# A change to a kernel

A Trainium2 kernel in raw Bass. Each change is traced through the code before it is run; then its result is given, and at the end why.

## The inputs

From the reference program:

~~~python
D_MODEL = 1024
BATCH = 1
SEQ = 256
DEPTH = 1
HEAD_DIM = 64
N_MOBA_HEADS = 6
N_DIFF_HEADS = 6
N_SB_HEADS = 6
DIFF_QK_DIM = HEAD_DIM // 2
MOBA_BLOCK = 256
MOBA_TOPK = 3
MOBA_Q_CHUNK = 64
Q_BLOCK = 128
D_FF = 2816
N_BRANCH = 3
LN_EPS = 1e-5
SUBLN_EPS = 1e-5
MOBA_W = N_MOBA_HEADS * HEAD_DIM
DIFF_QK_W = N_DIFF_HEADS * 2 * DIFF_QK_DIM
DIFF_V_W = N_DIFF_HEADS * HEAD_DIM
SB_W = N_SB_HEADS * HEAD_DIM
IN_SIZES = (MOBA_W, MOBA_W, MOBA_W, DIFF_QK_W, DIFF_QK_W, DIFF_V_W, SB_W, SB_W, SB_W, N_BRANCH * D_MODEL)
N_IN = 3 * MOBA_W + 2 * DIFF_QK_W + DIFF_V_W + 3 * SB_W + N_BRANCH * D_MODEL
F32 = jnp.float32
DEPTH_2 = 2
N_A_LAYERS = DEPTH_2 // 2
N_B_LAYERS = DEPTH_2 - N_A_LAYERS
CONV_WIDTH = 3
N_HEADS = 16
HEAD_DIM_2 = D_MODEL // N_HEADS
N_KV_GROUPS = 4
HEADS_PER_GROUP = N_HEADS // N_KV_GROUPS
CMP_BLOCK = 32
CMP_STRIDE = 16
CMP_HIDDEN = 4 * HEAD_DIM_2
SEL_BLOCK = 64
N_SELECT = 16
WINDOW = 512
N_KV_SLOTS = 6
QUERY_CHUNK = 32
EPS = 1e-6
def setup_inputs(seed=0):
    out = dict(first_inputs(seed))
    for name, value in second_inputs(seed + 1).items():
        if name != "x":
            out[name + "_2"] = value
    return out
def setup_inputs(seed=0):
    import zlib
    import numpy as np
    out = dict(_drawn_inputs(seed))
    spreads = {}
    factors = {'b_gate': 8.0,
     'diff_lambda': 3.325,
     'diff_subln_g': 8.0,
     'ffn_norm_2': 3.505,
     'kv_norm_2': 8.0,
     'cmp_pos_2': 2.876,
     'cmp_b1_2': 41.066,
     'k_norm_2': 8.0,
     'q_norm_2': 8.0}
    for name, (base, spread) in spreads.items():
        noise = np.random.default_rng([zlib.crc32(name.encode()), seed]).standard_normal(out[name].shape)
        drawn = base * np.exp(spread * noise) if base else spread * noise
        out[name] = __import__('jax').numpy.asarray(drawn.astype(out[name].dtype))
    for name, factor in factors.items():
        out[name] = (out[name] * factor).astype(out[name].dtype)
    return out
~~~

## The kernel

This version passes the check below. Parts that the changes do not touch are left out, as marked.

~~~python
from contextlib import ExitStack
import concourse.bass as bass
from concourse import mybir
F32 = mybir.dt.float32
F32R = mybir.dt.float32r
BF16 = mybir.dt.bfloat16
ALU = mybir.AluOpType
ACT = mybir.ActivationFunctionType
AX = mybir.AxisListType
P = 128
D = 1024
KC = D // P
S = 256
NT = S // P
# ... lines 15 to 45 left out
def two_block_kernel(nc, t, out):
# ... lines 47 to 50 left out
    with ExitStack() as ctx:
# ... lines 52 to 83 left out
        X_PLACES = [(0, 0, bank[4]), (1, 0, bank[5]), (0, 1, bank[6]), (1, 1, bank[7])]
        MERGED_FIRST = [(0, 0, bank[6]), (1, 0, bank[7]), (0, 1, bank[0]), (1, 1, bank[1])]
        qk, v_mix, _, oT_hi, oT_lo, gates, b_gate, prob, probT, far, tmp, o_norm = layer_memory([
# ... lines 87 to 129 left out
        _, hT_hi, hT_lo, silu, h = layer_memory([
# ... lines 131 to 133 left out
        conv_v, conv_a, conv_c, conv_y, _, yT_hi, yT_lo, conv_b = layer_memory([
# ... lines 135 to 142 left out
        loaded_x = [[sem(f"loaded_x{i}_{half}") for half in range(2)] for i in range(NT)]
# ... lines 144 to 178 left out
        merged = sem("merged")
# ... lines 180 to 302 left out
        def normed_at(n, tt, which=None):
# ... lines 304 to 308 left out
        MOBA, DIFF, STICK = range(3)
        QKV = {"q, k of moba": ([(0, 256), (256, 256)], 4, 0), "k of moba, q of diff": ([(512, 256), (1152, 256)], 4, 4),
# ... lines 311 to 314 left out
        TILES = [("v of moba, sb",), ("v of diff",), ("q, k of moba",), ("k of moba, q of diff",), ("q, k of diff",),
                 ("gate", MOBA, 0), ("gate", MOBA, 1), ("q, k of sb",), ("branch", MOBA, 0), ("branch", MOBA, 1),
                 ("k, v of sb",), ("gate", DIFF, 0), ("gate", DIFF, 1), ("branch", DIFF, 0), ("branch", DIFF, 1),
                 ("gate", STICK, 0), ("gate", STICK, 1), ("branch", STICK, 0), ("branch", STICK, 1)]
        MIX_SLABS = [(i, kh) for i, what in enumerate(TILES[:16]) for kh in range(1 if what[0] == "branch" else 2)]
# ... lines 320 to 324 left out
        DIFF_GATED = 14
        MOBA_GATED = MIX_SLABS.index((TILES.index(("gate", MOBA, 1)), 1))
# ... lines 327 to 331 left out
        def summed_at(u):
            return (u - 3) // 2 if u % 2 == 1 and (u - 3) // 2 // BC == DIFF else None
# ... lines 334 to 337 left out
        def pair_of(tile):
            if tile == len(TILES) - 1:
# ... lines 340 to 343 left out
        def ends(d):
            tile, kh = MIX_SLABS[d]
            return tile if kh == 1 or TILES[tile][0] == "branch" else None
        def branch_slab(b, half):
            return MIX_SLABS.index((TILES.index(("branch", b, half)), 0))
        def before(u):
            return u if u // HEADS == DIFF or u == 2 * HEADS else u - 1
# ... lines 351 to 358 left out
        SCORES = [[3, 4, 5], [0, 1, 2]]
# ... lines 360 to 378 left out
        def width_of(k):
            n = max(m for m in range(len(phases)) if first_slab[m] <= k)
            d = k - first_slab[n]
            narrow = phases[n] == MIXER and d < len(MIX_SLABS) and TILES[MIX_SLABS[d][0]][0] in ("v of diff", "branch")
# ... lines 383 to 385 left out
        def _(sp):
# ... lines 387 to 430 left out
            for n, kind in enumerate(phases):
                s0 = first_slab[n]
                if kind == FFN:
                    gate, up, down = ffn_weights(ffn_number[n])
                    def gate_up(j, kh):
                        def pieces(slot):
                            dst = raw[:, slot, :].rearrange("p (k n) -> p k n", k=4)
                            at = slice(256 * j, 256 * (j + 1))
                            return [(dst[:, :, 0:256], half_rows(gate, kh)[:, :, at]),
# ... lines 440 to 460 left out
                elif kind == MIXER:
                    w = t["w_in"][0]
                    for d, (tile, kh) in enumerate(MIX_SLABS):
                        what = TILES[tile]
# ... lines 465 to 468 left out
                        if what[0] == "gate":
                            c0 = GATE0 + what[1] * D + what[2] * 512
                            load(s0 + d, columns(w, kh, [(c0, 256), (c0 + 256, 256)]))
                        elif what[0] == "branch":
                            wb = t[("w_br_moba", "w_br_diff", "w_br_sb")[what[1]]][0]
                            src = wb[:, what[2] * 512:(what[2] + 1) * 512].rearrange("(k p) n -> p k n", p=P)
# ... lines 475 to 478 left out
                        else:
                            spans = QKV[what[0]][0]
                            load(s0 + d, columns(w, kh, spans, sum(c for _, c in spans)))
                    for d in range(KC // 2):
                        load(s0 + 32 + d, rows(t["w_out"][0], 2 * d))
                elif kind == CONV:
# ... lines 485 to 494 left out
                elif kind == KV:
# ... lines 496 to 509 left out
                elif kind == NSA:
# ... lines 511 to 527 left out
        def _(pool):
# ... lines 529 to 595 left out
        def _(act):
# ... lines 597 to 599 left out
                slot, width = k % SLOTS, width_of(k)
                act.wait_ge(arrived[slot], 32 * (k // SLOTS + 1))
                nc.scalar.activation(w_hi[:, slot, 0:width], raw[:, slot, 0:width], ACT.Copy).then_inc(high_ready, 1)
            highs = [0]
            def split_to(k):
                while highs[0] <= k:
                    split(highs[0])
                    highs[0] += 1
            def evacuate_input(index, order=TOKENS_FIRST, first=0):
                for place, (tt, q, src) in enumerate(order, first):
                    act.wait_ge(xT_psum, 4 * index + place + 1)
                    nc.scalar.activation(xT_hi[:, 4 * q:4 * q + 4, tt * P:(tt + 1) * P],
                                         src[:].rearrange("p (k m) -> p k m", k=4), ACT.Copy).then_inc(xT_high, 1)
            def norm(n, tiles=range(NT)):
                if has_rms(n):
                    for tt in tiles:
                        for half in range(2):
                            if phases[n] == KV:
                                act.wait_ge(summed, summed_before(n))
                            elif half == 0:
                                act.wait_ge(row_half, rows_before[n] + tt + 1)
                            elif has_ln(n):
                                act.wait_ge(normed, normed_at(n, tt, LN))
                            else:
                                act.wait_ge(summed, summed_before(n) + tt + 1)
                            at, total = slice(half * 512, (half + 1) * 512), (8, 14)[half] + tt
                            nc.scalar.activation(z_sb[:, tt, at], x_sb[:, tt, at], ACT.Square,
                                                 accum_out=stats[:, total:total + 1]).then_inc(squared, 1)
            def boundary(n):
                split_to(first_slab[n + 1] + 5 - tail(n))
                if n < last:
                    for tt in range(NT):
                        norm(n, [tt])
                        if tt == 1:
                            split_to(first_slab[n + 1] + 3)
                        evacuate_input(inputs_before(n + 1), TOKENS_FIRST[2 * tt:2 * tt + 2], 2 * tt)
                        if tt == 0 and has_ln(n):
                            split_to(first_slab[n + 1] + 3)
            def opening_part(kh, c, chunks, done):
                at = slice(512 * c, 512 * (c + chunks))
                nc.scalar.activation(w_hi[:, kh, at], raw[:, kh, at], ACT.Copy).then_inc(done, 1)
            nc.scalar.preload_act_table_set("silu_and_others")
            evacuate_input(0, X_PLACES[0:1])
            act.wait_ge(first_arrived, 32)
            opening_part(0, 0, 2, first_high)
            act.wait_ge(arrived[0], 32)
            opening_part(0, 2, 1, first_high)
            opening_part(0, 3, 1, high_ready)
            evacuate_input(0, X_PLACES[1:4], 1)
            act.wait_ge(second_arrived, 32)
            opening_part(1, 0, 2, second_high)
            act.wait_ge(arrived[1], 32)
            opening_part(1, 2, 2, high_ready)
            highs[0] = 2
            split_to(LEAD - 1)
            for n, kind in enumerate(phases):
                s0 = first_slab[n]
                if kind == MIXER:
                    def tile_out(tile):
                        what = TILES[tile]
                        if what[0] in QKV:
                            _, blocks, first = QKV[what[0]]
                            act.wait_ge(slab_used, s0 + MIX_SLABS.index((tile, 1)) + 1)
                            if what[0] == "k, v of sb":
                                nc.scalar.activation(v_mix[:, :, 2 * BW:2 * BW + 256], pair_of(tile)[1][:].rearrange("p (t n) -> p t n", t=NT),
                                                     ACT.Copy).then_inc(pair_read[tile % 2], 1)
                            for i in range(blocks // 2):
                                at, src = first + 2 * i, pair_of(tile)[i][:].rearrange("p (k m) -> p k m", k=2)
                                queries = min(2, max(0, 4 * BC + BC - at)) if at >= 4 * BC else 0
                                if 0 < queries < 2:
                                    nc.scalar.activation(qk[:, at:at + queries, :], src[:, 0:queries, :], ACT.Copy, scale=HD ** -0.5)
                                    at, src, queries = at + queries, src[:, queries:, :], 0
                                nc.scalar.activation(qk[:, at:first + 2 * i + 2, :], src, ACT.Copy,
                                                     scale=HD ** -0.5 if queries else 1.0).then_inc(pair_read[tile % 2], 1)
                    def sigmoids(tile):
                        what = TILES[tile]
                        if what[0] == "gate" and what[2] == 1:
# ... lines 677 to 683 stand in the diff
                            act.wait_ge(gate_sum, 4 * b + 2 * half + tt + 1)
                            nc.scalar.activation(g, g, ACT.Sigmoid).then_inc(gated, 1)
                    def logs_of(u):
                        p, z, k = prob[:, u % 2, :], bank[4 + u % 2][:, 0:BW], 3 * (u - 2 * HEADS)
                        act.wait_ge(scored, u + 1)
                        act.wait_ge(probT_psum, before(u))
                        nc.scalar.activation(p, z, ACT.Abs).then_inc(logs, 1)
                        act.wait_ge(logs, k + 1)
                        nc.scalar.activation(p, p, ACT.Exp, scale=-1.0).then_inc(logs, 1)
                        act.wait_ge(logs, k + 2)
                        nc.scalar.activation(p, p, ACT.Ln, bias=1.0).then_inc(logs, 1)
                    def weights_of(u):
                        b = u // HEADS
                        if b == STICK:
                            p = prob[:, u % 2, :]
                            act.wait_ge(score_read, u + 1)
                            nc.scalar.activation(p, p, ACT.Exp).then_inc(prob_ready, 1)
                            return
                        scale = HD ** -0.5 if b == MOBA else DIFF_SCALE
                        act.wait_ge(neg_ready, u + 1)
                        for m in range(1 if b == MOBA else 2):
                            side = u % 2 if b == MOBA else m
                            for i, at in enumerate((ROWS_A, ROWS_B)):
                                c = 2 * m + i
                                ins = nc.scalar.activation(prob[:, side, at], prob[:, side, at], ACT.Exp, scale=scale,
                                                           bias=head_max[:, u % 2, c:c + 1],
                                                           accum_out=head_sum[:, u % 2, c:c + 1])
                        ins.then_inc(exped, 1)
                    def transposed(u):
                        act.wait_ge(probT_psum, u + 1)
                        if u >= 2:
                            act.wait_ge(o_psum, u - 1)
                        nc.scalar.activation(probT[:, u % 2, :], bank[6][:, 0:BW], ACT.Copy).then_inc(probT_ready, 1)
                    def pair_out(p, src):
                        b = p // BC
                        if b > 0:
                            act.wait_ge(slab_used, s0 + branch_slab(b - 1, 1) + 1)
                        nc.scalar.activation(oT_hi[:, p % BC, :], src, ACT.Copy).then_inc(oT_high, 1)
                    def pair_begins(p):
                        act.wait_ge(o_psum, 2 * p + 2)
                        if p // BC != DIFF:
                            pair_out(p, bank[7][:, 0:S])
                            return
                        k = p - BC
                        act.wait_ge(oT_ready, p - 1)
                        nc.scalar.activation(o_of[p % 2], bank[7][:, 0:S], ACT.Copy).then_inc(o_copied, 1)
                        act.wait_ge(o_copied, k + 1)
                        nc.scalar.activation(ms_of[p % 2], o_of[p % 2], ACT.Square).then_inc(o_square, 1)
                    def pair_roots(p):
                        k = p - BC
                        act.wait_ge(o_spread, k + 1)
                        if k > 0:
                            act.wait_ge(o_normed, k)
                        nc.scalar.activation(o_root, ms_of[p % 2], ACT.Ln).then_inc(o_log, 1)
                        act.wait_ge(o_log, k + 1)
                        nc.scalar.activation(o_root, o_root, ACT.Exp, scale=-0.5).then_inc(o_rstd, 1)
                    def tiles(i, leave):
                        for d in ROUND[i]:
                            if ends(d) is not None:
                                leave(ends(d))
                    split_to(s0 + 2 + MIX_LEAD)
                    tile_out(TILES.index(("q, k of moba",)))
                    split_to(s0 + 4 + MIX_LEAD)
                    nc.scalar.preload_act_table_set("natural_log_exp_and_others")
                    weights_of(0)
                    split_to(s0 + 5 + MIX_LEAD)
                    tile_out(TILES.index(("k of moba, q of diff",)))
                    split_to(s0 + 7 + MIX_LEAD)
                    for u in range(3 * HEADS):
                        ended, behind = ended_at(u), normed_pair(u)
                        early = behind is not None and u >= 2 * HEADS
                        if early:
                            act.wait_ge(o_normed, behind - BC + 1)
                            pair_out(behind, o_of[behind % 2])
                        tiles(u + 1, tile_out)
                        transposed(u)
                        if u + 1 == 2 * HEADS:
                            logs_of(u + 1)
                            logs_of(u + 2)
                        if ended is not None and ended // BC == DIFF:
                            pair_begins(ended)
                        if u + 1 < 3 * HEADS:
# ... lines 766 to 771 stand in the diff
                            act.wait_ge(o_normed, LAST_NORM - BC + 1)
                            pair_out(LAST_NORM, o_of[LAST_NORM % 2])
                        if u > 0 and MOBA_GATED in ROUND[u]:
                            split_to(s0 + ROUND[u][-1] + MIX_LEAD)
# ... lines 776 to 784 stand in the diff
                            pair_roots(summed_at(u))
                        tiles(u + 1, sigmoids)
                        if u != 3 * HEADS - 2 and MOBA_GATED not in ROUND[u + 1]:
                            split_to(s0 + ROUND[u + 1][-1] + MIX_LEAD)
                    pair_begins(3 * BC - 1)
                    gate_half(STICK, 0)
                    split_to(s0 + 34)
                    evacuate_input(inputs_before(n) + 1, MERGED_FIRST[0:2])
                    gate_half(STICK, 1)
                    split_to(s0 + 35)
                    evacuate_input(inputs_before(n) + 1, MERGED_FIRST[2:4], 2)
                    boundary(n)
                if kind == CONV:
                    split_to(s0 + 4)
                    for half in range(2):
                        act.wait_ge(slab_used, s0 + 2 * half + 2)
                        for tt in range(NT):
                            nc.scalar.activation(conv_b[:, tt, 512 * half:512 * (half + 1)], bank[2 * half + tt][:], ACT.Copy)\
                                .then_inc(conv_b_ready, 1)
                        split_to(s0 + 5 + 2 * half)
                    for j in range(4):
                        k = s0 + 4 + 2 * j
                        split_to(k + LEAD)
                        act.wait_ge(slab_used, k + 2)
                        if j >= 2:
                            act.wait_ge(conv_v_ready, j - 1)
                        nc.scalar.activation(conv_c[:, j % 2, :], bank[4 * (j % 2)][:], ACT.Copy).then_inc(conv_c_ready, 1)
                        split_to(k + 1 + LEAD)
                        act.wait_ge(conv_y_ready, j + 1)
                        nc.scalar.activation(yT_hi[:, 2 * j:2 * j + 2, :], conv_y[:, j % 2, :].rearrange("p (k m) -> p k m", k=2),
                                             ACT.Copy).then_inc(yT_high, 1)
                    boundary(n)
                if kind == KV:
                    split_to(s0 + 4)
                    act.wait_ge(xc_zero, 1)
                    nc.scalar.activation(tokens_of(xc_hi)[:, :, GROUPS, 0:32:2], cols[:, POS:POS + 32].rearrange("p (a c) -> p a c", a=2),
                                         ACT.Copy).then_inc(xc_high, 1)
                    split_to(s0 + 5)
                    for tt in range(NT):
                        norm(n, [tt])
                    def keys_out(slot, used):
                        v = (v_sel, v_win)[slot]
                        act.wait_ge(slab_used, s0 + used)
                        for tt in range(NT):
                            nc.scalar.activation(key_sq[:, slot, tt, :], bank[2 * slot + tt][:, 0:S], ACT.Square).then_inc(key_squared, 1)
                        for tt in range(NT):
                            nc.scalar.activation(v[:, tt, :], bank[2 * slot + tt][:, S:2 * S], ACT.Copy).then_inc(values_ready, 1)
                    keys_out(0, 2)
                    split_to(s0 + 8)
                    act.wait_ge(slab_used, s0 + 5)
                    for kv in range(2):
                        for gp in range(2):
                            src = bank[4 + kv][HD * gp:HD * (gp + 1), :].rearrange("p (b m) -> p b m", b=2)
                            for on in range(2):
                                nc.scalar.activation(tokens_of(xc_hi)[HD * on:HD * (on + 1), kv, gp:GROUPS:2, 0:S - on], src[:, :, on:S],
                                                     ACT.Copy).then_inc(xc_high, 1)
                    split_to(s0 + 9)
                    keys_out(1, 6)
                    evacuate_input(inputs_before(n + 1), TOKENS_FIRST[0:2])
                    split_to(s0 + 10)
                    def hidden_out(kv):
                        act.wait_ge(slab_used, s0 + 8 + 2 * kv)
                        nc.scalar.activation(hid_row[:, kv, :], bank[6 + kv][0:CMP_ROWS, 0:CMP_HID], ACT.Copy).then_inc(hid_rows, 1)
                    def hidden_gelu(kv):
                        act.wait_ge(bias_ready, kv + 1)
                        for hb in range(2):
                            nc.scalar.activation(hid[:, kv, hb, :], hidden_of(kv, hb)[:, 0:GROUPS * 16], ACT.Gelu_apprx_tanh,
                                                 bias=cmp_bias[:, kv, hb:hb + 1]).then_inc(hid_ready, 1)
                    hidden_out(0)
                    evacuate_input(inputs_before(n + 1), TOKENS_FIRST[2:4], 2)
                    split_to(s0 + 11)
                    hidden_gelu(0)
                    hidden_out(1)
                    split_to(s0 + 12)
                    hidden_gelu(1)
                    split_to(s0 + 13)
                    act.wait_ge(cmp_psum, 1)
                    nc.scalar.activation(kc_sq[:], bank[6][0:GROUPS * 16, 0:HD], ACT.Square, accum_out=kc_ms[:, 0:1]).then_inc(kc_squared, 1)
# ... lines 863 to 966 left out
        def _(dve):
# ... lines 968 to 991 left out
            def add_output(n, tt, factor, y_at):
# ... lines 993 to 995 left out
                for half in range(2):
                    if tt == 1 and n == last and half == 0:
                        dve.wait_ge(last_half, 1)
                    elif tt == 1:
# ... lines 1000 to 1087 left out
            for n, kind in enumerate(phases):
                s0 = first_slab[n]
                if kind == MIXER:
                    def tile_out(tile):
                        what, src = TILES[tile], pair_of(tile)
                        if what[0] in QKV and QKV[what[0]][1] == 0:
                            dve.wait_ge(slab_used, s0 + MIX_SLABS.index((tile, 1)) + 1)
                            for tt in range(NT):
                                if what[0] == "v of moba, sb":
                                    nc.vector.tensor_copy(v_mix[:, tt, 2 * BW + 256:3 * BW], src[tt][:, BW:512])
                                c0 = 0 if what[0] == "v of moba, sb" else BW
                                nc.vector.tensor_copy(v_mix[:, tt, c0:c0 + BW], src[tt][:, 0:BW]).then_inc(pair_read[tile % 2], 1)
                        elif what[0] == "gate":
                            _, b, half = what
# ... lines 1102 to 1104 left out
                            if b > 0:
                                dve.wait_ge(merged, 4 * b)
# ... lines 1107 to 1110 left out
                        elif what[0] == "branch":
                            _, b, half = what
                            at = slice(half * 512, (half + 1) * 512)
                            dve.wait_ge(slab_used, s0 + branch_slab(b, half) + 1)
                            for tt in range(NT):
                                dve.wait_ge(gated, 4 * b + 2 * half + tt + 1)
                                y = z_sb[:, tt, at]
                                if b == MOBA:
                                    nc.vector.tensor_tensor(y, gates[:, tt, at], src[tt][:], ALU.mult).then_inc(merged, 1)
                                else:
                                    dve.wait_ge(merged, 4 * b)
                                    step(nc.vector.tensor_tensor(gates[:, tt, at], gates[:, tt, at], src[tt][:], ALU.mult))
                                    nc.vector.tensor_tensor(y, y, gates[:, tt, at], ALU.add).then_inc(merged, 1)
                            dve.wait_ge(merged, 4 * b + 2 * half + 2)
# ... lines 1125 to 1146 left out
                    def weights_of(u):
# ... lines 1148 to 1163 left out
                        if b == DIFF:
# ... lines 1165 to 1168 left out
                        if b == DIFF:
# ... lines 1170 to 1190 left out
                    diff_branch = TILES.index(("branch", DIFF, 0))
                    def tiles(i):
# ... lines 1193 to 1205 left out
                    for u in range(3 * HEADS):
# ... lines 1207 to 1211 left out
                        tiles(u + 1)
# ... lines 1213 to 1227 left out
                        if u == DIFF_GATED:
                            split_to(s0 + low_of(u, True))
                            tile_out(diff_branch)
                        if ended is not None and ended // BC != DIFF:
# ... lines 1232 to 1241 left out
                    tile_out(TILES.index(("branch", STICK, 0)))
                    split_to(s0 + 34)
                    tile_out(TILES.index(("gate", STICK, 1)))
                    evacuate_input(inputs_before(n) + 1, MERGED_FIRST[0:2])
                    tile_out(TILES.index(("branch", STICK, 1)))
# ... lines 1247 to 1354 left out
                if kind == NSA:
# ... lines 1356 to 1404 left out
                    def weigh(w):
                        pair, rest, branch = w // 4, (w // 2) % 2, 1 + w % 2
# ... lines 1407 to 1409 left out
                        gate = branch_gate[:].rearrange("p t (q g e r c) -> p t q g e r c", q=2, g=2, e=2, c=3)[:, :, pair, :, rest, :, branch]
                        nc.vector.tensor_tensor(sel_coef[:, w % 2, :, :].rearrange("p t (g r) -> p t g r", g=2),
                                                sel_sum[:, w % 2, :, :].rearrange("p t (g r) -> p t g r", g=2), gate, ALU.mult).then_inc(sel_weighed, 1)
# ... lines 1413 to 1470 left out
                    gate = branch_gate[:].rearrange("p t (h c) -> p t h c", c=3)[:, :, :, 0]
                    step(nc.vector.tensor_tensor(total, total, gate, ALU.mult))
# ... lines 1473 to 1569 left out
        def _(pe):
# ... lines 1571 to 1589 left out
            def project(n, s0, slabs, lhs_hi, lhs_lo, ready, second_free=None, behind_first=None):
                def part(d, tiles, known=False, between=None, halves=range(2)):
                    hi, lo = slab_view((s0 + d) % SLOTS, 2, D)
                    each = [(c, slice(tt * P, (tt + 1) * P), slice(half * 512, (half + 1) * 512), Y[tt][half][:])
                            for c in range(2) for tt in tiles for half in halves]
# ... lines 1595 to 1599 left out
                    for i, (c, toks, at, o) in enumerate(each):
                        if between and i == len(each) // 2:
                            between()
# ... lines 1603 to 1621 left out
                for tt in range(NT):
                    for d in range(first, slabs):
                        between = None
                        if tt == 0:
                            ready(d)
                        elif d == slabs - 1 and n < last:
                            between = lambda: next_input(n + 1, 0)
# ... lines 1629 to 1631 left out
                        else:
                            ins = part(d, [tt], tt == 1, between)
                        if tt == 1:
                            ins.then_inc(slab_used, 1)
                        elif d == slabs - 1:
                            ins.then_inc(y_ready, 1)
            def feature_slab(k, kh, banks, blocks):
                hi, lo = slab_view(k % SLOTS, 4, 512)
                pe.wait_ge(high_ready, k + 1)
                for c in range(4):
                    for fb in range(blocks):
                        at, o = slice(fb * P, (fb + 1) * P), banks[fb // 2][:, (fb % 2) * S:(fb % 2 + 1) * S]
# ... lines 1644 to 1647 left out
                for c in range(4):
                    for fb in range(blocks):
                        at, o = slice(fb * P, (fb + 1) * P), banks[fb // 2][:, (fb % 2) * S:(fb % 2 + 1) * S]
# ... lines 1651 to 1660 left out
            def slab_high(k, kh, width, at, dst, shared=False, tiles=range(NT), between=None):
                hi, lo = slab_view(k % SLOTS, 4, width)
                each = [(c, tt, slice(tt * P, (tt + 1) * P)) for c in range(4) for tt in tiles]
                pe.wait_ge(high_ready, k + 1)
                for c, tt, toks in each:
                    nc.tensor.matmul(dst(tt), xT_hi[:, 4 * kh + c, toks], hi[:, c, at], start=kh == 0 and c == 0 and not (shared and tt),
                                     stop=False, skip_group_check=True)
                if between:
                    between()
                for c, tt, toks in each:
                    nc.tensor.matmul(dst(tt), xT_lo[:, 4 * kh + c, toks], hi[:, c, at], start=False, stop=False, skip_group_check=True)
            def slab_low(k, kh, width, at, dst, tiles=range(NT)):
                hi, lo = slab_view(k % SLOTS, 4, width)
                pe.wait_ge(low_ready, k + 1)
                for c in range(4):
                    for tt in tiles:
                        ins = nc.tensor.matmul(dst(tt), xT_hi[:, 4 * kh + c, tt * P:(tt + 1) * P], lo[:, c, at], start=False,
                                               stop=kh == 1 and c == 3, skip_group_check=True)
                return ins
            def token_slab(k, kh, width, at, dst, shared=False, tiles=range(NT), between=None):
                slab_high(k, kh, width, at, dst, shared, tiles, between)
                return slab_low(k, kh, width, at, dst, tiles)
# ... lines 1683 to 1699 left out
            def gates_in(half, kh, tt):
                ins = token_slab(first_slab[CONV_AT] + 2 * half + kh, kh, 512, slice(0, 512), lambda tt: bank[2 * half + tt][:], tiles=[tt])
# ... lines 1702 to 1709 left out
            def x_input(place):
                tt, q, _ = X_PLACES[place]
# ... lines 1712 to 1720 left out
            def second_products():
# ... lines 1722 to 1729 left out
                slab_low(1, 1, 512, slice(0, 512), lambda tt: bank[tt][:]).then_inc(slab_used, 1)
            def busy(count):
                for _ in range(count):
# ... lines 1733 to 1755 left out
            for n, kind in enumerate(phases):
                s0 = first_slab[n]
                if kind == FFN:
                    f = ffn_number[n]
                    def gate_up(j, kh, tiles=range(NT)):
                        ins = token_slab(s0 + 2 * j + kh, kh, 512, slice(0, 512), lambda tt: bank[2 * (j % 2) + tt][:], tiles=tiles)
                        if NT - 1 in tiles:
# ... lines 1763 to 1791 left out
                            gate_up(j, 0)
                            hidden(j - 1)
                            if behind_kv(n) and j == 2:
                                pe.wait_ge(cmp_ready, 2)
                                transpose_keys(1, 6)
                            gate_up(j, 1)
                            return
                        if j == turned + 1:
                            pe.wait_ge(hT_ready, FT * f + j - 1)
                        if j >= turned + 2:
                            pe.wait_ge(up_joined, joined_before[n] + j - turned - 1)
                        if j == 3 and n == 0:
                            pe.wait_ge(cols_ready, 1)
                        if j == 3 and behind_kv(n):
                            pe.wait_ge(keys_ready, 2)
                        features(j, 0)
                        if j == turned:
                            hidden(j - 1)
                        features(j, 1)
                    def first_tiles(j, kh):
                        def work(tt):
                            gate_up(j, kh, [tt])
                            if (j, kh, tt) == (1, 0, 1):
                                hidden(0)
                        return work
                    if n == 0:
                        pe.wait_ge(xT_ready, 4)
                        second_products()
                        tile(1)
                    elif behind_kv(n):
                        for tt in range(NT):
                            pe.wait_ge(xT_ready, 4 * inputs_before(n) + 2 * tt + 2)
                            gate_up(0, 0, [tt])
                        transpose_hidden(1)
                        gate_up(0, 1)
                        compressed()
                        pe.wait_ge(key_normed, 2)
                        tile(1)
                    elif has_ln(n - 1) and has_rms(n - 1):
                        def high(kh, tt, between=None):
                            slab_high(s0 + 2 + kh, kh, 512, slice(0, 512), lambda tt: bank[2 + tt][:], tiles=[tt], between=between)
                        for tt in range(NT):
                            for kh in range(2):
                                pe.wait_ge(xT_ready, 4 * inputs_before(n) + 2 * tt + kh + 1)
                                gate_up(0, kh, [tt])
                            high(0, tt)
                            if tt == 0:
                                high(1, 0, lambda: next_input(n, 1))
                            else:
                                hidden(0)
                                high(1, 1)
                        for kh in range(2):
                            slab_low(s0 + 2 + kh, kh, 512, slice(0, 512), lambda tt: bank[2 + tt][:]).then_inc(slab_used, 1)
                    else:
                        by_token(n, [first_tiles(j, kh) for j in range(2) for kh in range(2)], 2 if not has_ln(n - 1) else 3)
                    def transpose_keys(slot, b):
                        for blk in range(2):
                            for tt in range(NT):
                                o = bank[b][:, blk * S + tt * P:blk * S + (tt + 1) * P]
                                ins = nc.tensor.transpose(o, key_n[:, slot, tt, blk * P:(blk + 1) * P], ident[:])
                        ins.then_inc(keyT_psum, 1)
                    for j in range(1, 3):
                        if j > 1:
                            tile(j)
                        if behind_kv(n) and j == 1:
                            pe.wait_ge(kc_normed, 1)
                            nc.tensor.transpose(bank[6][:, P:P + GROUPS * 16], kc_n[:], ident[0:GROUPS * 16, 0:GROUPS * 16]).then_inc(kcT_psum, 1)
                            pe.wait_ge(cmp_ready, 1)
                            transpose_keys(0, 7)
                        if n == 0 and j == 1:
                            pe.wait_ge(loaded_rows, 16 * 9)
                            nc.tensor.transpose(bank[7][:, 0:ROWS], z_sb[0:ROWS, 0, 0:P], ident[0:ROWS, 0:ROWS]).then_inc(cols_psum, 1)
                    for j in range(3, FT):
                        tile(j)
                    pe.wait_ge(up_joined, joined_before[n] + FT - 1 - token_tiles(n))
                    project(n, s0 + 2 * FT, FC // 2, hT_hi, hT_lo, lambda d: pe.wait_ge(hT_ready, FT * f + d + 1))
                if kind == MIXER:
# ... lines 1869 to 1877 stand in the diff
                            pe.wait_ge(low_ready, k + 1)
                            hi, lo = slab_view(k % SLOTS, BC, 512)
                            for c in range(BC):
                                for tt in range(NT):
                                    toks = slice(tt * P, (tt + 1) * P)
                                    ins = product(banks[tt][:], oT_hi[:, c, toks], oT_lo[:, c, toks], hi[:, c, :], lo[:, c, :],
                                                  c == 0, c == BC - 1)
                        else:
                            spans, blocks, _ = QKV[what[0]]
                            width = sum(c for _, c in spans)
                            if blocks:
                                ins = feature_slab(k, kh, banks, blocks)
                            if blocks == 2:
                                ins = token_slab(k, kh, width, slice(256, 512), lambda tt: banks[1][:, tt * 256:(tt + 1) * 256], True)
                            if blocks == 0:
                                ins = token_slab(k, kh, width, slice(0, width), lambda tt: banks[tt][:, 0:width], tiles=tokens)
                        if NT - 1 in tokens:
                            ins.then_inc(slab_used, 1)
                    def projected(name):
                        tile = TILES.index((name,))
                        pe.wait_ge(pair_read[tile % 2], pair_reads(tile) + 2)
                    def head_rows(u, m=0):
                        b, hd = u // HEADS, u % HEADS
                        rows_at = slice(HD * (hd % 2) + 32 * m, HD * (hd % 2) + 32 * m + (32 if b == DIFF else HD))
                        return qk[rows_at, 2 * BC * b + hd // 2, :], qk[rows_at, 2 * BC * b + BC + hd // 2, :]
                    def two_maps(u):
                        if before(u) > 0:
                            pe.wait_ge(score_read, before(u))
                        for m in range(2):
                            dst, (q, key) = bank[4 + m], head_rows(u, m)
                            nc.tensor.matmul(dst[:, ROWS_A], q[:, 0:P], key[:, 0:P], start=True, stop=True)
                            ins = nc.tensor.matmul(dst[:, ROWS_B], q[:, P:S], key, start=True, stop=True)
                        ins.then_inc(scored, 1)
                    def two_heads(u):
                        if before(u + 1) > 0:
                            pe.wait_ge(score_read, max(before(u), before(u + 1)))
                        heads = [(bank[4 + e], *head_rows(u + e)) for e in range(2)]
                        masked = u // HEADS == STICK
                        for dst, q, key in heads:
                            nc.tensor.matmul(dst[:, ROWS_B], q[:, P:S], key, start=True, stop=not masked, skip_group_check=masked)
                        for dst, q, key in heads:
                            ins = nc.tensor.matmul(dst[:, ROWS_A], q[:, 0:P], key[:, 0:P], start=not masked, stop=not masked, skip_group_check=masked)
                            if not masked:
                                ins.then_inc(scored, 1)
                        if masked:
                            for dst, q, key in heads:
                                o = dst[:].rearrange("p (r m) -> p r m", m=S)[:, :, 0:P]
                                nc.tensor.matmul(o, ident_b[:], near[:].unsqueeze(1).to_broadcast([P, 2, P]), start=False, stop=True,
                                                 skip_group_check=True).then_inc(scored, 1)
                    def transpose_weights(u):
                        side = 0 if u // HEADS == DIFF else u % 2
                        pe.wait_ge(prob_ready, u + 1)
                        if u > 0:
                            pe.wait_ge(probT_ready, u)
                        for i in range(3):
                            ins = nc.tensor.transpose(bank[6][:, i * P:(i + 1) * P], prob[:, side, i * P:(i + 1) * P], ident[:])
                        ins.then_inc(probT_psum, 1)
                    def pair_outputs(p):
                        b, hd = p // BC, 2 * (p % BC)
                        pe.wait_ge(probT_ready, 2 * p + 2)
                        if hd == 0:
                            for name in (["v of moba, sb"], ["v of diff"], ["k, v of sb"])[b]:
                                projected(name)
                        if p > 0 and (p - 1) // BC == DIFF:
                            pe.wait_ge(o_spread, p - BC)
                        elif p > 0:
                            pe.wait_ge(oT_ready, p)
                        halves = [bank[7][HD * e:HD * (e + 1), :] for e in range(2)]
                        values = [[v_mix[:, tt, b * BW + (hd + e) * HD:b * BW + (hd + e + 1) * HD] for tt in range(NT)] for e in range(2)]
                        for e in range(2):
                            nc.tensor.matmul(halves[e][:, 0:S], values[e][0], probT[:, e, 0:S], start=True, stop=False, skip_group_check=True)
                        for e in range(2):
                            nc.tensor.matmul(halves[e][:, P:S], values[e][1], probT[:, e, S:S + P], start=False, stop=True,
                                             skip_group_check=True).then_inc(o_psum, 1)
                    def square_sums(p):
                        pe.wait_ge(o_square, p - BC + 1)
                        nc.tensor.matmul(bank[7][:, S:2 * S], same_head[:], ms_of[p % 2], start=True, stop=True).then_inc(o_sums, 1)
# ... lines 1955 to 1961 left out
                    for u in range(3 * HEADS):
# ... lines 1963 to 1967 left out
                        if u % 2 == 1 and (u - 3) // 2 // BC == DIFF:
# ... lines 1969 to 1981 left out
                        elif u == 2 * HEADS - 1:
                            two_heads(u + 1)
                        elif hd == 0 or u == 2:
                            two_heads(u + 2)
                    first_input = 4 * (inputs_before(n) + 1)
                    slab(ROUND[-1][0], between=lambda: pair_outputs(3 * BC - 1))
                    for d in ROUND[-1][1:-1]:
                        slab(d)
                    pe.wait_ge(merged, 10)
                    transpose_input(z_sb, MERGED_FIRST[0:2])
                    slab(ROUND[-1][-1])
                    def second_half():
                        pe.wait_ge(merged, 12)
# ... lines 1995 to 2019 left out
                if kind == KV:
                    def keys_values(d, slot, kh, tt):
                        ins = token_slab(s0 + d, kh, 512, slice(0, 512), lambda tt: bank[2 * slot + tt][:], tiles=[tt])
# ... lines 2023 to 2054 left out
                if kind == NSA:
# ... lines 2056 to 2075 left out
                    def queries_at(j, kh, tt):
                        pe.wait_ge(xT_ready, 4 * inputs_before(n) + 2 * tt + kh + 1)
                        ins = token_slab(s0 + 2 * j + kh, kh, 512, slice(0, 512), lambda tt: bank[Q_IN[j][tt]][:], tiles=[tt])
                        if tt == NT - 1:
                            ins.then_inc(slab_used, 1)
                        elif kh == 1:
# ... lines 2082 to 2094 left out
                    def scores(w):
# ... lines 2096 to 2099 left out
                        banks = [bank[i] for i in SCORES[w % 2]]
                        for b in range(3):
                            blocks = 4 if b == 0 else 2
                            o = banks[b][:].rearrange("p (r m) -> p r m", r=blocks)[:, :, (S - P) * (b > 0):]
                            nc.tensor.matmul(o, ident_b[:], causal[:].unsqueeze(1).to_broadcast([P, blocks, P]), start=True, stop=False,
                                             skip_group_check=True)
                        for tt, i in SCORE_ORDER:
# ... lines 2107 to 2110 left out
                            ins = nc.tensor.matmul(banks[b][:, at], query(g, r, tt), key, start=False, stop=True, skip_group_check=True)
# ... lines 2112 to 2216 left out
~~~

## The check

Each version is built for the chip and then run in the instruction-level simulator with its race detector on. The run must end, and the outputs must be finite and agree with the reference within bounds. A version can fail by a data race, a semaphore race, a deadlock, NaN or inf, wrong values, a read of memory that it has not written, or a refusal by the build. The simulator fills memory that was never written with NaN and refuses most reads of bytes that still belong to an earlier tile. The race detector takes semaphore waits and drains, with what follows from them, as order. Queue order serves between TensorE's matmuls and transposes, except in the row-tile case below; on another engine it does not order a compute instruction's write after an earlier compute instruction's read, whatever the distance. It also counts as data races, when nothing orders them, two engines on one PSUM bank and 32-partition quadrant, reads included; two matmuls from different row tiles of one tiling mode into one bank and quadrant; and two Pool instructions in which different Q7 cores both read or both write the same 16 partitions, the cores being counted from each operand's start partition. A wait on an engine's compute instruction covers its earlier compute instructions. Most reads of SBUF or PSUM bytes last written under another tensor's name are refused, padding included.

## Change 1, to the kernel above

~~~diff
--- before.py
+++ after.py
@@ -677,7 +677,7 @@
                             if what[1] != DIFF:
                                 for half in range(2):
                                     gate_half(what[1], half)
-                            nc.scalar.preload_act_table_set("natural_log_exp_and_others")
+                                nc.scalar.preload_act_table_set("natural_log_exp_and_others")
                     def gate_half(b, half):
                         for tt in range(NT):
                             g = gates[:, tt, half * 512:(half + 1) * 512]
@@ -766,6 +766,10 @@
                             weights_of(u + 1)
                         if u == LAST_NORMED:
                             pair_roots(LAST_NORM)
+                        if u == DIFF_GATED:
+                            for half in range(2):
+                                gate_half(DIFF, half)
+                            nc.scalar.preload_act_table_set("natural_log_exp_and_others")
                         if 2 * HEADS + 1 < u + 2 < 3 * HEADS:
                             logs_of(u + 2)
                         if u == LAST_NORMED:
@@ -776,9 +780,6 @@
                         if behind is not None and not early:
                             act.wait_ge(o_normed, behind - BC + 1)
                             pair_out(behind, o_of[behind % 2])
-                        if u == DIFF_GATED:
-                            for half in range(2):
-                                gate_half(DIFF, half)
                         if ended is not None and ended // BC != DIFF:
                             pair_begins(ended)
                         if summed_at(u) is not None and u != LAST_NORMED:
@@ -1869,9 +1870,16 @@
                     def slab(d, tokens=range(NT), between=None):
                         tile, kh = MIX_SLABS[d]
                         what, k, banks = TILES[tile], s0 + d, pair_of(tile)
-                        if kh == 0 and 2 <= tile < len(TILES) - 1:
+                        behind_branch = kh == 0 and what[0] == "gate" and TILES[tile - 2][0] == "branch"
+                        if kh == 0 and 2 <= tile < len(TILES) - 1 and not behind_branch:
                             pe.wait_ge(pair_read[tile % 2], pair_reads(tile))
-                        if what[0] == "gate":
+                        if behind_branch:
+                            _, b, half = TILES[tile - 2]
+                            for tt in range(NT):
+                                pe.wait_ge(merged, 4 * b + 2 * half + tt + 1)
+                                slab_high(k, kh, 512, slice(0, 512), lambda tt: banks[tt][:], tiles=[tt])
+                            ins = slab_low(k, kh, 512, slice(0, 512), lambda tt: banks[tt][:])
+                        elif what[0] == "gate":
                             ins = token_slab(k, kh, 512, slice(0, 512), lambda tt: banks[tt][:], between=between)
                         elif what[0] == "branch":
                             pe.wait_ge(oT_ready, BC * (what[1] + 1))
~~~

### Trace

1. Hunks in order.
 - Hunk 1 (ACT, `sigmoids`): the `natural_log_exp_and_others` preload moves under `what[1] != DIFF`.
 - Hunk 2 (ACT, loop over u): at u == 14, `gate_half(DIFF, 0)` and `(DIFF, 1)` plus a preload now stand after `weights_of(15)` and before `logs_of(16)`. They touch `gates`, `gate_sum` and `gated`.
 - Hunk 3 removes the old place, after `pair_out(behind, ...)`.
 - Hunk 4 (PE, `slab`): a gate tile's kh 0 slab whose tile minus 2 is a branch no longer waits on `pair_read`. It waits on `merged` per token tile, then runs `slab_high` per tile and one `slab_low`. Banks are `pair_of(tile)`; `slab_used` follows.

2. Hunk 1: does any function lose its table? The preload changes no data. The Trainium skill's ScalarE page says that a pass of the compiler back end puts a load before each activation that needs one. This costs at most time.

3. Hunk 2: can ACT now wait too early? `gate_half` waits `gate_sum` at 5, 6, 7, 8, incremented by DVE for tiles 11 and 12. Behind it in ACT order now stand `logs_of(16)` and perhaps pair_out of LAST_NORM or `behind`. A cycle needs DVE to require those before the gate tile 12. DVE takes `tile_out(diff_branch)` at the same u == 14, after `tiles(15)`, and that already needs `gated` 5. The DVE lines between, and `ROUND`, are left out, so no cycle is shown. The `gated` order on ACT stays MOBA, DIFF, STICK, as STICK comes after the loop.

4. Hunk 4: which tiles qualify? With TILES numbered 0 to 18, branches are 8, 9, 13, 14, 17, 18 and gates 5, 6, 11, 12, 15, 16. Tile minus 2 is a branch for 11 (9), 15 (13) and 16 (14). Tile 12 has 10 behind it, so it keeps the old path.

5. Does `merged` cover the bank reads? Tile 11: b=0, half=1, so the waits are 3 and 4. Tile 15: b=1, half=0, so 5 and 6. Tile 16: 7 and 8. DVE increments once per tt, half after half, at `nc.vector.tensor_tensor(y, gates[:, tt, at], src[tt][:], ALU.mult).then_inc(merged, 1)`. For DIFF, the read of `src[tt]` is an earlier DVE instruction than the counted add. A wait on the add covers it. Token tile tt reads and rewrites bank tt of the pair, provided `pair_of` goes by parity for these tiles; its odd case printed is the last tile only. ACT's older reads of that pair were waited for when the branch began.

6. Are the products complete? `slab_high(..., tiles=[tt])` starts at kh 0, c 0 per bank, adds hi and lo inputs, and `slab_low` adds the rest with stop False. The kh 1 slab finishes. The last `ins` carries `slab_used`. Numbers agree with `token_slab`.

7. What else did the old gate line carry? It was `token_slab(..., between=between)`. The new arm passes no `between`. Is a `between` ever given to such a slab? One printed call does: `slab(ROUND[-1][0], between=lambda: pair_outputs(3 * BC - 1))`. In `slab` only the gate arm uses `between`; branch and QKV arms ignore it. So in the passing kernel `ROUND[-1][0]` is a gate slab.

8. Which one? The first 28 entries of `MIX_SLABS` come from `TILES[:16]` and end with 15 kh 0 at 26 and 15 kh 1 at 27. Four more follow, since `w_out` begins at s0 + 32: 16 twice, 17, 18. Can 16 kh 1 lie in a round that ACT visits? ACT visits `ROUND[1]` to `ROUND[18]` through `tiles(u + 1, sigmoids)`; then `sigmoids(16)` would wait for `gate_sum` 12 ahead of `pair_begins(8)`, while DVE takes gate STICK 1 only after branch STICK 0, which needs pair 8. So it is not there, and the final round is a later one containing 16 kh 1.

9. The first slab of that round is then 15 kh 0, 15 kh 1 or 16 kh 0. Lines 320 to 324, which settle it, are left out. Cutting the list at 16 tiles suggests that tile 16's two slabs are placed around 17, with 16 kh 0 at 28 heading the final round. Both kh 0 choices enter the new arm; only 15 kh 1 keeps `between`.

10. On the new arm `pair_outputs(8)` is never issued. `o_psum` stays at 16; ACT's `pair_begins(8)` waits for `2 * p + 2` = 18. `oT_ready` never reaches 9, so PE stops at the branch slab 17. Every engine hangs.

11. Weighing: the bank hand-over closes through `merged`, and the hoisted gate shows no cycle. The dropped `between` is the strongest fault, certain if the final round opens with a kh 0 slab, which looks likelier than not. The forecast is a deadlock, with the left-out `ROUND` as the doubt.

Verdict before the run: it deadlocks (chance of passing: 38 in 100).

### Result

The version deadlocked.

~~~text
DeadlockException: Deadlock detected!
simulate(): machine quiescent with 20 timeline(s) still parked — deadlock:
  core 0 I-1525: parked on SemWait { wait: SyncWait { sync_type: semaphore, id: 137, ant_name: Some("o_psum"), wait_mode: sem_ge_imm, wait_value: Some(18), wait_reg: None }, receive_overhead_ns: 4 }
  core 0 I-276: parked on SemWait { wait: SyncWait { sync_type: semaphore, id: 108, ant_name: Some("slab_used"), wait_mode: sem_ge_imm, wait_value: Some(63), wait_reg: None }, receive_overhead_ns: 0 }
  core 0 I-3529: parked on SemWait { wait: SyncWait { sync_type: semaphore, id: 145, ant_name: Some("oT_high"), wait_mode: sem_ge_imm, wait_value: Some(9), wait_reg: None }, receive_overhead_ns: 7 }
  core 0 I-7641: parked on SemWait { wait: SyncWait { sync_type: semaphore, id: 146, ant_name: Some("oT_ready"), wait_mode: sem_ge_imm, wait_value: Some(9), wait_reg: None }, receive_overhead_ns: 12 }
  core 0 I-951: parked on SemWait { wait: SyncWait { sync_type: semaphore, id: 227, ant_name: Some("spread"), wait_mode: sem_ge_imm, wait_value: Some(3), wait_reg: None }, receive_overhead_ns: 35 }
[cut]
~~~

## Trying a fix

Steps 7 and 10 found it: the new arm drops `between`, so `pair_outputs(3 * BC - 1)` is never issued. I-1525 waits for `o_psum` 18, I-3529 for `oT_high` 9, I-7641 for `oT_ready` 9. The list is cut. The arm must pass `between` exactly once.

~~~diff
--- before.py
+++ after.py
@@ -1878,5 +1878,6 @@
                             for tt in range(NT):
                                 pe.wait_ge(merged, 4 * b + 2 * half + tt + 1)
-                                slab_high(k, kh, 512, slice(0, 512), lambda tt: banks[tt][:], tiles=[tt])
+                                slab_high(k, kh, 512, slice(0, 512), lambda tt: banks[tt][:], tiles=[tt],
+                                          between=between if tt == NT - 1 else None)
                             ins = slab_low(k, kh, 512, slice(0, 512), lambda tt: banks[tt][:])
                         elif what[0] == "gate":
~~~

With `between` passed for the last token tile, `pair_outputs(8)` is issued once, `o_psum` reaches 18, and `oT_high` and `oT_ready` can reach 9. It stands behind the waits for `merged` 7 and 8, which come from the DIFF branch and should not need pair 8. The products in bank 7 leave the gate banks alone. The remaining risk is a race hidden by the deadlock, in the hand-over through `merged` or in left-out lines; passing looks likely. Chance of passing: 85 in 100.

The patched version passed the check.

The run confirms that the missing `between` was the fault, and that no race or wrong value was hidden behind the deadlock in the simulator; the patched version was not run on a chip. The patch cures the fault and gives up no part of the change. `if between: between()` between the loop and `slab_low` would be another place. The hoisted `gate_half` and the `merged` waits passed together, so neither is proven alone. That the callback stands behind the waits for `merged` 7 and 8 assumes that 16 kh 0 opens the final round. `ROUND` is left out, and with 15 kh 0 the counts would be 5 and 6.

## Why change 1 failed

The deciding rule comes from the code: a wait for a count that no issued instruction supplies never ends. Before the change the gate arm's `token_slab(..., between=between)` handed the callback on, and that alone issued the last pair's increments. A chip would hang too, since its engines synchronise through the same semaphores; not run.

The trace in hindsight. Step 7 decided it, by seeing that the new arm lost `between`, and step 10's arithmetic holds. Steps 8 and 9 rested on the left-out `ROUND`, and the guess that 16 kh 0 heads the final round is not printed; the result settles only that the opening slab takes the new arm. Steps 3 and 5 rested on left-out lines of DVE order and `pair_of`. The patched version, which keeps the hoisted `gate_half(DIFF, half)` and the `merged` waits, passes the simulator, so those fears did not come true in that run.

To carry over. When a change adds a special arm ahead of a general one, check that every callback or argument the general arm forwarded is forwarded in the new arm too, and count the increments that callback issues against the waits for them.
